# A change to a kernel

A Trainium2 kernel in Tile. Each change is traced through the code before it is run; then its result is given, and at the end why.

## The inputs

From the reference program:

~~~python
D_MODEL = 1024
BATCH = 1
SEQ = 256
DEPTH = 2
FOURIER_WIDTH = D_MODEL // 2
FOURIER_GROUPS = 4
CONV_WIDTH = D_MODEL // 2
CONV_KERNEL = 31
HEAD_DIM = 64
N_Q_HEADS = D_MODEL // HEAD_DIM
N_KV_HEADS = N_Q_HEADS // 4
WINDOW = 128
BLOCK = 128
ROPE_THETA = 10000.0
N_EXPERTS = 16
EXPERT_FF = D_MODEL
CAPACITY_FACTOR = 2
EPS = 1e-6
N_EVEN = (DEPTH + 1) // 2
N_ODD = DEPTH // 2
F32 = jnp.float32
DEPTH_2 = 1
GRID_W = 64
CTX_LEN = 256
N_MIX_GROUPS = 4
D_GROUP = D_MODEL // N_MIX_GROUPS
D_MIX = N_MIX_GROUPS * D_GROUP
A_HEADS = 4
A_QK = 32
A_V = D_GROUP // A_HEADS
Q_BLOCK = 128
ROPE_BASE = 10000.0
B_HEADS = 4
B_DIM = D_GROUP // B_HEADS
WIN_R = 8
WIN_C = 16
POOL_SIZES = (2, 4, 8, 16)
POOL_CH = D_GROUP // len(POOL_SIZES)
HY_CH = D_GROUP
HY_ORDER = 2
HY_SHORT = 3
HY_BANDS = 16
HY_EMB = 1 + 2 * HY_BANDS
HY_HIDDEN = 64
HY_SIN_FREQ = 1.0
HY_MIN_DECAY = math.log(1e-2) / 1.5
HY_MAX_DECAY = math.log(1e-2) / 0.3
N_EXPERT_GROUPS = 4
TOPK_GROUPS = 1
TOP_K = 2
def setup_inputs(seed=0):
    out = dict(first_inputs(seed))
    for name, value in second_inputs(seed + 1).items():
        if name != "x":
            out[name + "_2"] = value
    return out
def setup_inputs(seed=0):
    import zlib
    import numpy as np
    out = dict(_drawn_inputs(seed))
    spreads = {}
    factors = {'mix_norm_g': 8.0,
     'ffn_norm_g': 3.786,
     'conv_b': 3.47,
     'conv_ln_g': 8.0,
     'conv_ln_b': 8.0,
     'attn_sink': 8.0,
     'router_b': 8.0,
     'b_rpb_2': 34.04,
     'a_lambda_2': 3.678,
     'pool_scale_2': 2.865}
    for name, (base, spread) in spreads.items():
        noise = np.random.default_rng([zlib.crc32(name.encode()), seed]).standard_normal(out[name].shape)
        drawn = base * np.exp(spread * noise) if base else spread * noise
        out[name] = jnp.asarray(drawn.astype(out[name].dtype))
    for name, factor in factors.items():
        out[name] = (out[name] * factor).astype(out[name].dtype)
    return out
~~~

## The kernel

This version passes the check below. Parts that the changes do not touch are left out, as marked.

~~~python
import math
from contextlib import ExitStack, contextmanager
import numpy as np
import concourse.bass as bass
import concourse.tile as tile
from concourse import mybir
from concourse._compat import with_exitstack
F32 = mybir.dt.float32
BF16 = mybir.dt.bfloat16
I32 = mybir.dt.int32
U32 = mybir.dt.uint32
AF = mybir.ActivationFunctionType
OP = mybir.AluOpType
AX = mybir.AxisListType
PSUM = bass.MemoryType.PSUM
D = 1024
S = 256
E = 16
# ... lines 19 to 30 left out
        self.at, self.n, self.parts = {}, 0, []
# ... lines 32 to 36 left out
        self.at[name] = (self.n, w)
# ... lines 38 to 51 left out
    p.add("iota_r", np.tile(np.arange(256), (128, 1)))
# ... lines 53 to 214 left out
    for nm, w in (("fc_w_out", i["fc_w_out"][0]), ("attn_w_out", wo), ("w_out_2", i["w_out_2"][0])):
# ... lines 216 to 228 left out
        self.tiles = tiles
    def __getitem__(self, at):
        return self.tiles[at[1] // 2][(at[0], at[1] % 2) + tuple(at[2:])]
class Stream:
    def __init__(self, nc, pool, order):
        self.nc, self.pool, self.order = nc, pool, order
        self.tiles, self.freed = {}, set()
        self.issued = 0
    def pump(self):
        while self.issued < len(self.order):
# ... lines 239 to 243 left out
            for i, (key, shape) in enumerate(zip(keys, shapes)):
                v = t[:, i * SLOT:i * SLOT + int(np.prod(shape))]
                self.tiles[key] = v.rearrange("p (a b) -> p a b", a=shape[0]) if len(shape) == 2 else v
# ... lines 247 to 250 left out
    def get(self, key):
        self.pump()
        while key not in self.tiles:
            self.starved()
        return self.tiles[key]
# ... lines 256 to 258 left out
def weave(*gens):
    live = [list(g) if isinstance(g, tuple) else [g, 1] for g in gens]
    while live:
        for g in list(live):
            for _ in range(g[1]):
                try:
                    next(g[0])
# ... lines 266 to 268 left out
def run(g):
    for _ in g:
        pass
@with_exitstack
def trunk_kernel(ctx: ExitStack, tc: tile.TileContext, I: dict, O: dict):
    nc = tc.nc
    V, A, G, T = nc.vector, nc.scalar, nc.gpsimd, nc.tensor
    keep = ctx.enter_context(tc.tile_pool(name="keep", bufs=1, reuse_waits="tile"))
# ... lines 277 to 280 left out
    small = ctx.enter_context(tc.tile_pool(name="small", bufs=2))
# ... lines 282 to 287 left out
    vec = keep.tile([128, I["vec"].shape[1]], F32, name="vec")
    nc.sync.dma_start(vec, I["vec"])
    x = keep.tile([128, 2, D], F32, name="x")
# ... lines 291 to 295 left out
    def cv(name, p0=0, p1=128):
        o, w = MC.at[name]
        return cst[p0:p1, o:o + w]
# ... lines 299 to 301 left out
    ident = cv("ident")
    order = []
    def put(ap, *keys):
        if len(keys) == 1:
            order.append((keys, [ap.shape[1:]], ap))
        else:
            order.append((keys, [ap.shape[2:]] * 2, ap.rearrange("p i a b -> p (i a b)")))
# ... lines 309 to 319 left out
    def by_cols(key, cs):
        for c in cs:
            put(I[key][CHUNKS[key].index(c)], ((key, c), 0), ((key, c), 1))
    def rows_at(key, per):
        return lambda kt: st.get((key, kt // per))[:, kt % per]
    def free(key, n):
        st.done(*[(key, i) for i in range(n)])
    def experts(l, lo=0, hi=E):
# ... lines 328 to 362 left out
    for e in range(E):
        for nm in ("w1", "w3", "w2"):
# ... lines 365 to 368 left out
    for i, nm in enumerate(("c", "c2", "cx")):
        A.activation(cond[:, i], vv(nm), AF.Silu)
    both = keep.tile([128, 8, 2, 16], F32, name="cond_both")
    V.tensor_copy(both, cond[:, 1:3].rearrange("p e k -> p k e")[:, :, :, None].to_broadcast([128, 8, 2, 16]))
    ada, gqs = {}, {}
    queue_behind = []
    def ada_steps(key, cnd, bias, lo, ctx_too=False, wide=False, on_v=""):
        nm = f"{key[0]}{key[1]}"
# ... lines 377 to 381 left out
        def add_rows_(kt, w, into):
            c = cond[:, 1 if key[0] == 2 else 0, kt:kt + 1]
            for h in range(0, w.shape[-1], 1024):
# ... lines 385 to 389 left out
        def over_partitions(src, m):
            acc, n = bank(), src.shape[-1] // (128 // m)
            for q in range(128 // m):
                T.matmul(acc[m * q:m * q + m, :n], cv("ones")[:, :m], src[:, q * n:(q + 1) * n], start=True, stop=True)
            return acc
        acc = None if "s" in on_v else bank()
        for kt in range(8):
            while not st.ready((key, "ss", kt)):
                yield True
            w = st.get((key, "ss", kt))
            if acc is None:
# ... lines 401 to 410 left out
        if acc is None:
            acc = over_partitions(w0, 32)
            st.done((key, "ss", 0))
        row = small.tile([128, 512], F32, name="adrow", bufs=1)
# ... lines 415 to 436 left out
        for i in range(4):
            while not st.ready((key, "g", i)):
                yield True
            w = st.get((key, "g", i))
            for k in range(2):
                kt = 2 * i + k
                if acc is None:
# ... lines 444 to 448 left out
            if i or acc is not None:
# ... lines 450 to 452 left out
        if acc is None:
# ... lines 454 to 457 left out
    def ada_first(l, h):
        return ada_steps((l, h), lambda kt, m: cond[:, 0, kt:kt + 1].to_broadcast([128, m]), I["ada_b"][l, h], 0,
                         on_v=ON_V[l, h])
    def ada_second(h):
        if h == 0:
            cnd = lambda kt, m: both[:, kt].rearrange("p e r -> p (e r)")
        else:
            cnd = lambda kt, m: cond[:, 1, kt:kt + 1].to_broadcast([128, m])
# ... lines 466 to 468 left out
    def part(g, n):
        for _ in range(n):
            next(g)
            yield
    def fill(n=1):
        while n and fillers:
            try:
                if next(fillers[0]):
                    return True
                n -= 1
            except StopIteration:
                fillers.pop(0)
# ... lines 481 to 490 left out
    def sums(ss, b, h, src):
        junk = bank()
        A.activation(junk, src[:, b, h * 512:(h + 1) * 512], AF.Square, accum_out=ss[:, b, h:h + 1])
    def all_sums(src):
        ss = small.tile([128, 2, 2], F32, name="ss")
        for b in range(2):
            for h in range(2):
                sums(ss, b, h, src)
# ... lines 499 to 501 left out
        A.activation(spare, after, AF.Sqrt, scale=0.0)
    def inv_root(m, n=2):
        r = small.tile([128, 8], F32, name="root")[:, :n]
        t = small.tile([128, 8], F32, name="step", bufs=1)[:, :n]
# ... lines 506 to 508 left out
        V.tensor_tensor(t, t, m, op=OP.mult)
        V.scalar_tensor_tensor(r, t, 1.5, r, op0=OP.add, op1=OP.mult)
        return r
    def rstd(ss):
        r = small.tile([128, 2], F32, name="r")
        V.tensor_tensor(r, ss[:, :, 0], ss[:, :, 1], op=OP.add)
        V.tensor_scalar(r, r, 1.0 / D, EPS, op0=OP.mult, op1=OP.add)
        return inv_root(r)
    def scale_rows(n, src, r):
        V.tensor_scalar(n[:, 0], src[:, 0], r[:, 0:1], None, op0=OP.mult)
        A.activation(n[:, 1], src[:, 1], AF.Copy, scale=r[:, 1:2])
# ... lines 520 to 529 left out
    def modulate(hT, ps4, shsc):
        for d2, p in enumerate(ps4):
# ... lines 532 to 548 left out
    def gate_rows(gb, gq):
        for h in range(2):
            p = bank()
            for q in range(2):
                r = 32 * (2 * h + q)
                T.matmul(p[:, q * 256:(q + 1) * 256], ident[:, r:r + 1].to_broadcast([128, 128]), gq, start=True, stop=True)
# ... lines 555 to 560 left out
    def add_gated(acc, gb, b, h, pool, ss, tag, bufs=2):
        hs = slice(h * 512, (h + 1) * 512)
        t = pool.tile([128, 512], F32, name=tag, bufs=bufs)
        V.tensor_tensor(t, acc, gb[h], op=OP.mult)
        V.tensor_tensor(x[:, b, hs], x[:, b, hs], t, op=OP.add)
        sums(ss, b, h, x)
    def filters(spec):
        L, L2 = filter_consts(), I["fw_pack"]
        fl, fw = st.get(("fl", 0))[:, 0], st.get(("fw", 0))[:, 0]
# ... lines 570 to 574 left out
        with tc.tile_pool(name="filt", bufs=1, reuse_waits="tile") as wk:
            w3 = fc_("w3", 65)
            h = fc_("zT", 33)
            for k, w in enumerate((fc_("w1", 33), fc_("w2", 64))):
# ... lines 579 to 591 left out
            for b in range(2):
                for o in range(2):
                    p = bank()
                    T.matmul(p, h[:, b * 128:(b + 1) * 128], w3[:, o * 512:(o + 1) * 512], start=True, stop=True)
                    V.tensor_tensor(hf[:, b, o], p.rearrange("p (e c) -> p e c", e=2),
                                    dec[:, b][:, None, :].to_broadcast([128, 2, 256]), op=OP.mult)
            yield
            rn = wk.tile([128, 2, 256], F32, name="rn")
            for o in range(2):
                p = bank()
                for b in range(2):
                    sq = sd[:, o, b]
                    A.activation(sq, hf[:, b, o].rearrange("p e c -> p (e c)"), AF.Square)
                    T.matmul(p, cv("ones"), sq, start=b == 0, stop=b == 1)
# ... lines 606 to 613 left out
            for b in range(2):
                for j, op in enumerate((OP.add, OP.subtract)):
# ... lines 616 to 628 left out
    def reduce_angle(r, ang, shape, pool):
        k = pool.tile(shape, F32, name="turns", bufs=1)
        V.tensor_scalar(k, ang, 1.0 / (2 * math.pi), MAGIC, op0=OP.mult, op1=OP.add)
        V.tensor_scalar(k, k, -MAGIC, None, op0=OP.add)
        src = ang
        for c in TWO_PI:
            V.scalar_tensor_tensor(r, k, -c, src, op0=OP.mult, op1=OP.add)
            src = r
        V.tensor_scalar(r, r, PI_IN, -PI_IN, op0=OP.min, op1=OP.max)
    def mixer0():
        L0 = l0_consts()
        with tc.tile_pool(name="m0", bufs=1, reuse_waits="tile") as wk, ExitStack() as inner:
# ... lines 641 to 643 left out
            mixT = wk.tile([128, 8, S], F32, name="mixT")
# ... lines 645 to 648 left out
            tp = st.get(("tp", 0))
# ... lines 650 to 652 left out
            for dst, nm, j in ((kc[:, 0], "tc", 0), (kc[:, 1], "tc", 1), (ks[:, 0], "ts", 0), (ks[:, 1], "ts", 1), (kb, "tb0", 0)):
# ... lines 654 to 658 left out
            for _ in range(8):
                next(a00)
# ... lines 661 to 674 left out
            with tc.tile_pool(name="m0a", bufs=1, reuse_waits="tile") as wa:
                hT = wa.tile([128, 8, S], F32, name="hT")
# ... lines 677 to 686 left out
                dft = st.get(("dft", 0))
# ... lines 688 to 696 left out
            wb = inner.enter_context(tc.tile_pool(name="m0b", bufs=1, reuse_waits="tile"))
            Y = [wb.tile([128, 512], F32, name=f"Y{f}") for f in range(4)]
            for j in range(2):
                re, im = U[j], U[2 + j]
                t = wb.tile([128, 512], F32, name="yt", bufs=2)
                V.tensor_tensor(Y[j], re, kc[:, j], op=OP.mult)
                V.tensor_tensor(t, im, ks[:, j], op=OP.mult)
                V.tensor_tensor(Y[j], Y[j], t, op=OP.subtract)
                t = wb.tile([128, 512], F32, name="yt", bufs=2)
                V.tensor_tensor(Y[2 + j], im, kb if j == 0 else kc[:, 1], op=OP.mult)
                V.tensor_tensor(t, re, ks[:, j], op=OP.mult)
                V.tensor_tensor(Y[2 + j], Y[2 + j], t, op=OP.add)
            c0 = st.get(("c0", 0))
# ... lines 710 to 723 left out
            st6 = small.tile([128, 2, 6], F32, name="st6")
            mv = small.tile([128, 2, 2], F32, name="mv")
            rs = small.tile([128, 2], F32, name="rs")
            z = ug
            pc = []
            for b in range(2):
                p = bank()
                T.matmul(p, cv("ones", 0, 1), cb, start=True, stop=False)
                for f in (0, 2, 1, 3):
                    T.matmul(p, inv[:, f, b * 128:(b + 1) * 128], Y[f], start=False, stop=f == 3)
# ... lines 734 to 736 left out
            V.tensor_scalar(rs, mv[:, :, 1], EPS, None, op0=OP.add)
            rs = inv_root(rs)
            for b in range(2):
                V.tensor_scalar(z[:, b], pc[b], mv[:, b, 0:1], rs[:, b:b + 1], op0=OP.subtract, op1=OP.mult)
# ... lines 741 to 767 left out
            gb = gate_rows([wb.tile([128, 512], F32, name=f"Y{h}") for h in range(2)], gqs[0, 0])
            ss = small.tile([128, 2, 2], F32, name="ss")
# ... lines 770 to 776 left out
    def router_setup(key, rw, rb, pool):
# ... lines 778 to 780 left out
        V.tensor_tensor(w[:, :, :16], vv(rw).rearrange("p (k e) -> p k e", k=8), shsc[:, 1][:, :, None].to_broadcast([128, 8, 16]), op=OP.mult)
        p = bank()
        for kt in range(8):
            T.matmul(p[:, :16], shsc[:, 0, kt:kt + 1].to_broadcast([128, 128]), vv(rw)[:, kt * 16:kt * 16 + 16],
                     start=kt == 0, stop=kt == 7)
        bias = pool.tile([128, 16], F32, name="rbias")
        if rb is None:
# ... lines 788 to 791 left out
    def router(nT, w, bias, lg, r):
# ... lines 793 to 797 left out
        parts = small.tile([128, S], F32, name="parts", bufs=1)
        for b, copy in enumerate((V.tensor_copy, A.copy)):
            copy(parts[:, b * 128:(b + 1) * 128], p[:, b * 128:(b + 1) * 128])
        p = bank()
        for b in range(2):
            T.matmul(p[:, b * 16:b * 16 + 16], parts[:, b * 128:(b + 1) * 128], cv("sum4"), start=True, stop=True)
        for b in range(2):
            V.scalar_tensor_tensor(lg[:, b], p[:, b * 16:b * 16 + 16], r[:, b:b + 1], bias, op0=OP.mult, op1=OP.add)
        mx = small.tile([128, 2], F32, name="mx")
        V.tensor_reduce(mx, lg, axis=AX.X, op=OP.max, negate=True)
        den = small.tile([128, 2], F32, name="den")
# ... lines 809 to 811 left out
        V.tensor_tensor(lg, lg, den[:, :, None].to_broadcast([128, 2, 16]), op=OP.mult)
    def moe_ec(l, ss, side=None, last=None):
        shsc, gq = ada[l, 1], gqs[l, 1]
        with tc.tile_pool(name=f"moe{l}", bufs=1, reuse_waits="tile") as wk:
            n = wk.tile([128, 2, D], F32, name="n")
            oh = wk.tile([128, 2, 512], F32, name="oh")
            cc = wk.tile([128, 20], F32, name="cc")
            xgs = {}
            def gather(g):
                xg = xgs[g] = wk.tile([128, 8, 128], F32, name="xg", bufs=2)
                for d4 in range(2):
                    p = bank()
                    for j in range(4):
                        dt = 4 * d4 + j
                        for b in range(2):
                            T.matmul(p[:, j * 128:(j + 1) * 128], n[:, b, dt * 128:(dt + 1) * 128],
                                     oh[:, b, g * 128:(g + 1) * 128], start=b == 0, stop=b == 1)
                    for j in range(4):
                        dt = 4 * d4 + j
                        if j % 2:
                            A.activation(xg[:, dt], p[:, j * 128:(j + 1) * 128], AF.Identity,
                                         bias=shsc[:, 0, dt:dt + 1], scale=shsc[:, 1, dt:dt + 1])
                        else:
                            V.tensor_scalar(xg[:, dt], p[:, j * 128:(j + 1) * 128], shsc[:, 1, dt:dt + 1],
                                            shsc[:, 0, dt:dt + 1], op0=OP.mult, op1=OP.add)
            nT = [wk.tile([128, 8, 128], F32, name="xg", bufs=2) for _ in range(2)]
# ... lines 838 to 848 left out
            afs = [wk.tile([16, S], F32, name="hid", bufs=2) for _ in range(2)]
# ... lines 850 to 861 left out
            bd = wk.tile([128, D], F32, name="Y")[:16, :512].rearrange("p (a b) -> p a b", a=16)
            pi = bank()
            for e0, e1 in ((0, 4), (4, 16)):
                V.tensor_tensor(bd[:, e0:e1], idx[:, None, :].to_broadcast([16, e1 - e0, 32]),
                                ident[:16, e0:e1, None].to_broadcast([16, e1 - e0, 32]), op=OP.mult)
                T.matmul(pi[:, 32 * e0:32 * e1], cv("ones", 0, 16), bd[:, e0:e1].rearrange("p a b -> p (a b)"), start=True, stop=True)
                for b in range(2):
                    V.tensor_scalar(oh[:, b, 32 * e0:32 * e1], pi[:, 32 * e0:32 * e1], cv("iota_c")[:, b:b + 1], None, op0=OP.is_equal)
# ... lines 870 to 872 left out
            V.tensor_copy(rep[:, 0], vals[:, None, :].to_broadcast([16, 4, 32]))
            V.tensor_tensor(rep[:, 1], idx[:, None, :].to_broadcast([16, 4, 32]),
                            cv("m4", 0, 16).rearrange("p (a b) -> p a b", a=4), op=OP.mult)
            p = bank()
            T.matmul(p[:, 0:16], rep[:, 0].rearrange("p a b -> p (a b)"), ident[:16, :16], start=True, stop=True)
            T.matmul(p[:, 16:20], rep[:, 1].rearrange("p a b -> p (a b)"), cv("g4", 0, 16), start=True, stop=True)
            V.tensor_copy(cc, p[:, :20])
            def proj32(key, lhs):
                p = bank()
                for i in range(4):
                    w = st.get((key, i))
# ... lines 884 to 890 left out
            ss = small.tile([128, 2, 2], F32, name="ss")
            for g in range(4):
                Y = wk.tile([128, D], F32, name="Y")
                gT = wk.tile([128, S], F32, name="gT")
                V.tensor_scalar(gT, cv("iota_r"), cc[:, 16 + g:17 + g], None, op0=OP.is_equal)
                for j in range(4):
                    e = 4 * g + j
                    xg = xgs[g]
                    pg = proj32(("gate", l, e), lambda kt: xg[:, kt, 32 * j:32 * j + 32])
                    sg = wk.tile([128, 256], F32, name="sg", bufs=2)
                    A.activation(sg, pg[:, :256], AF.Silu)
                    if e == E - 1:
                        table_of_roots(sg[0:1, 0:1])
                    pu = proj32(("up", l, e), lambda kt: xg[:, kt, 32 * j:32 * j + 32])
# ... lines 905 to 912 left out
                    for q in range(4):
                        V.scalar_tensor_tensor(Y[32 * j:32 * j + 32, q * 256:(q + 1) * 256], pd[32 * q:32 * q + 32, :256],
# ... lines 915 to 917 left out
                    if j == 0 and g == 3 and last is not None:
                        fg = wk.tile([128, 2, 512], F32, name="oh")
                        g_ = I["final_norm_g"]
                        G.dma_start(fg.rearrange("p a b -> p (a b)"), bass.AP(tensor=g_.tensor, offset=g_.offset, ap=[[0, 128], [1, D]]))
                    if side and side.get(e):
                        side[e](wk)
                for b in range(2):
                    for h in range(2):
                        p = bank()
                        T.matmul(p, gT[:, b * 128:(b + 1) * 128], Y[:, h * 512:(h + 1) * 512], start=True, stop=True)
                        hs = slice(h * 512, (h + 1) * 512)
                        if g < 3 or last is None:
# ... lines 930 to 939 left out
    def rope_setup():
        pos = small.tile([128, 2], F32, name="pos")
        V.tensor_copy(pos, posi)
        ang = small.tile([128, 2, 32], F32, name="ang", bufs=1)
        for b in range(2):
            V.tensor_scalar(ang[:, b], cv("invf"), pos[:, b:b + 1], None, op0=OP.mult)
        r = small.tile([128, 2, 32], F32, name="angr", bufs=1)
        reduce_angle(r, ang, [128, 2, 32], small)
        sn = keep.tile([128, 2, 2, 32], F32, name="rsin")
        cs = keep.tile([128, 2, 32], F32, name="rcos")
# ... lines 950 to 952 left out
        V.tensor_tensor(r, r, ang, op=OP.max)
        A.activation(cs, r, AF.Sin, scale=-1.0, bias=cv("halfpi"))
# ... lines 955 to 960 left out
        return sn, cs, maskb, idb, nsink
    def mixer1(ss, rope):
        sn, cs, maskb, idb, nsink = rope
        with tc.tile_pool(name="m1", bufs=1, reuse_waits="tile") as wk:
            n = wk.tile([128, 2, D], F32, name="n")
            hT = wk.tile([128, 8, S], F32, name="hT")
            qT = wk.tile([128, 2, 4, S], F32, name="qT")
            kT = wk.tile([128, 2, S], F32, name="kT")
# ... lines 969 to 973 left out
            def rope_part(c, b, p, nh):
# ... lines 975 to 977 left out
                V.tensor_tensor(q[:, :nh].rearrange("p h u r -> p (h u) r"), p[:, :nh * 64].rearrange("p (h r) -> p h r", r=32),
                                cs[:, b][:, None, :].to_broadcast([128, 2 * nh, 32]), op=OP.mult)
                for u in range(2):
                    V.tensor_tensor(t[:, :nh, u], pv[:, :, 1 - u], sn[:, b, u][:, None, :].to_broadcast([128, nh, 32]), op=OP.mult)
# ... lines 982 to 1015 left out
            def scores(k):
# ... lines 1017 to 1024 left out
                for u in range(2):
                    T.matmul(pp[u].rearrange("p (h k) -> p h k", h=2)[:, :, out], idb,
                             maskb[:, qb, None, :].to_broadcast([128, 2, 128]), start=False, stop=True)
# ... lines 1028 to 1030 left out
                for u in range(2):
                    h0 = 4 * u + 2 * i2
                    mx = small.tile([128, 2], F32, name="amx")
                    V.tensor_reduce(mx, pp[u].rearrange("p (h k) -> p h k", h=2), axis=AX.X, op=OP.max, negate=True)
# ... lines 1035 to 1040 left out
            def values(k):
# ... lines 1042 to 1046 left out
                for u in range(2):
                    e = P.pop((k, u))
# ... lines 1049 to 1059 left out
                if i2 == 1:
                    den, nm = dens[c, qb]
                    es = small.tile([128, 8], F32, name="es")
# ... lines 1063 to 1069 left out
                    for i in range(4):
                        for u in range(2):
                            T.matmul(p[64 * u:64 * u + 64, i * 128:(i + 1) * 128],
                                     den[:, 4 * u + i:4 * u + i + 1].to_broadcast([128, 64]), ident, start=True, stop=True)
# ... lines 1074 to 1084 left out
            ss = small.tile([128, 2, 2], F32, name="ss")
# ... lines 1086 to 1094 left out
            run(project(2))
            p0 = project(0)
            next(p0), next(p0)
            turn_part(kT, 2, 0)
            run(p0)
            p1 = project(1)
            next(p1), next(p1)
            turn_q(0)
            att = attention()
            for k in range(2):
                next(att)
                next(p1)
            turn_q(1)
            for k in range(2):
                next(att)
                fill(1)
            for k in range(4):
                next(att)
                next(att)
# ... lines 1114 to 1119 left out
            run(output(1, gb))
# ... lines 1121 to 1124 left out
    def minus_lambda(lam):
        lp = small.tile([128, 2, 32], F32, name="lp", bufs=1)
        al = vv("alam").rearrange("p (a d) -> p a d", a=4)
        V.tensor_tensor(lp, al[:, 0::2], al[:, 1::2], op=OP.mult)
        l2 = small.tile([128, 2], F32, name="l2", bufs=1)
        V.tensor_reduce(l2, lp, axis=AX.X, op=OP.add)
        A.activation(l2, l2, AF.Exp)
        V.tensor_tensor(lam, l2[:, 1:2], l2[:, 0:1], op=OP.subtract)
# ... lines 1133 to 1153 left out
    def to(dst, g, scale=None):
        p = yield from g
        if scale is None:
# ... lines 1157 to 1160 left out
    def mixer2(ss, ss2, spec, hcT, kT, va, bk, bv, lam):
        hkc, hks, hkb = spec["kc"], spec["ks"], spec["kb"]
        with tc.tile_pool(name="m2", bufs=1, reuse_waits="tile") as wk:
            n = wk.tile([128, 2, D], F32, name="n")
            hT = Parts([wk.tile([128, 512], F32, name="pe", bufs=10).rearrange("p (a b) -> p a b", a=2) for _ in range(4)])
            qT = wk.tile([128, 2, S], F32, name="qT")
            bq = wk.tile([128, 2, S], F32, name="bq")
# ... lines 1168 to 1172 left out
            def temp(shape=(512,)):
                t = wk.tile([128, 512], F32, name="pe", bufs=10)
                return t if len(shape) == 1 else t.rearrange("p (a b) -> p a b", a=shape[0])
            def t4(dst, src):
                p = bank()
                for j in range(2):
                    for b in range(2):
                        T.transpose(p[:, j * 256 + b * 128:j * 256 + b * 128 + 128], src(b)[:, j * 128:(j + 1) * 128], ident)
                A.copy(dst, p.rearrange("p (j s) -> p j s", j=2))
            ms = small.tile([128, 4], F32, name="r2")
            V.tensor_tensor(ms[:, 0:2], ss[:, :, 0], ss[:, :, 1], op=OP.add)
            V.tensor_tensor(ms[:, 2:4], ss2[:, :, 0], ss2[:, :, 1], op=OP.add)
            V.tensor_scalar(ms, ms, 1.0 / D, None, op0=OP.mult)
            V.tensor_scalar(ms[:, 0:2], ms[:, 0:2], EPS, None, op0=OP.add)
            V.scalar_tensor_tensor(ms[:, 2:4], ms[:, 0:2], EPS, ms[:, 2:4], op0=OP.mult, op1=OP.add)
            rs = inv_root(ms, 4)
            r1, r2 = rs[:, 0:2], rs[:, 2:4]
# ... lines 1190 to 1193 left out
            for b in range(2):
# ... lines 1195 to 1198 left out
                ac = cv("acos").rearrange("p (b r) -> p b r", b=2)[:, b]
                asn = cv("asin").rearrange("p (b r) -> p b r", b=2)[:, b]
# ... lines 1201 to 1204 left out
                V.tensor_tensor(q.rearrange("p (h r) -> p h r", r=16), p.rearrange("p (h r) -> p h r", r=16),
                                ac[:, None, :].to_broadcast([128, 32, 16]), op=OP.mult)
                for e in range(2):
                    V.tensor_tensor(tv[:, :, e], pv[:, :, 1 - e], asn[:, None, :].to_broadcast([128, 16, 16]), op=OP.mult)
                    V.tensor_tensor(qv[:, :, e], qv[:, :, e], tv[:, :, e], op=OP.subtract if e == 0 else OP.add)
                qr.append(q)
            run(to(va[:, 2:4], toks(hT, "k", 256)))
            free(("wi", "k"), 2)
            run(to(bq, feat(hT, "q", 256), 0.125))
# ... lines 1214 to 1231 left out
            def spread(f):
                p = bank()
                for j in range(2):
                    for qb in range(2):
                        for u in range(2):
                            T.matmul(p[64 * u:64 * u + 64, j * 256 + qb * 128:j * 256 + qb * 128 + 128],
                                     f[:, qb, 2 * j + u:2 * j + u + 1].to_broadcast([128, 64]), ident, start=True, stop=True)
                return p
            steps = [(qb, j) for qb in range(2) for j in range(2)]
            def attention_a():
# ... lines 1242 to 1248 left out
                def softmax(pp, qb, j):
                    nm = small.tile([128, 4], F32, name="nm2")
                    for i in range(4):
                        V.tensor_reduce(nm[:, i:i + 1], pp[i], axis=AX.X, op=OP.max, negate=True)
                    V.tensor_scalar(nm, nm, 32 ** -0.5, None, op0=OP.mult)
                    den = small.tile([128, 4], F32, name="den2")
# ... lines 1255 to 1260 left out
                    cf = small.tile([128, 2], F32, name="cf")
# ... lines 1262 to 1266 left out
                for t in range(4):
                    softmax(scores(*steps[t]), *steps[t])
                    yield
                    attend(po, es.pop(steps[t]), va, *steps[t])
                A.copy(oa, po)
                yield
            def after_a():
# ... lines 1274 to 1277 left out
                for qb in range(2):
                    for j in range(2):
                        T.matmul(p[:, 4 * qb + 2 * j:4 * qb + 2 * j + 2], sq[:, j * 256 + qb * 128:j * 256 + qb * 128 + 128],
                                 cv("half"), start=True, stop=True)
                d8 = den0.rearrange("p b h -> p (b h)")
                s8 = small.tile([128, 8], F32, name="oss")
# ... lines 1284 to 1291 left out
            def attention_b():
                bias = st.get(("wb", 0))
# ... lines 1294 to 1303 left out
                def softmax(pp, qb, j):
                    nm = small.tile([128, 4], F32, name="nm2")
                    den = small.tile([128, 4], F32, name="den2")
                    es[qb, j] = []
                    for i in range(2):
                        at = (2 * j + i) * 384 + (2 - 2 * qb) * 64
                        V.tensor_tensor(pp[i][:, 256:], pp[i][:, 256:], bias[:, at:at + 256], op=OP.add)
                        V.tensor_reduce(nm[:, i:i + 1], pp[i], axis=AX.X, op=OP.max, negate=True)
# ... lines 1312 to 1316 left out
                for t in range(4):
# ... lines 1318 to 1320 left out
                    attend(po, es.pop(steps[t]), bv, *steps[t])
# ... lines 1322 to 1329 left out
            def short(g, j0):
                p = yield from g
                for j in range(2):
                    c = j0 + j
                    ws = vv("hsw")[:, 3 * c:3 * c + 3]
                    A.activation(hs[:, c], p[:, j], AF.Identity, bias=vv("hsb")[:, c:c + 1], scale=ws[:, 1:2])
                    V.scalar_tensor_tensor(hs[:, c, 1:], p[:, j, :255], ws[:, 0:1], hs[:, c, 1:], op0=OP.mult, op1=OP.add)
                    V.scalar_tensor_tensor(hs[:, c, :255], p[:, j, 1:], ws[:, 2:3], hs[:, c, :255], op0=OP.mult, op1=OP.add)
                yield
            def pooling():
                pm = temp((2, 256))
                mt = st.get(("pl", 0)).rearrange("p (g b t) -> p g b t", g=4, b=2)
# ... lines 1342 to 1358 left out
            def hyena():
                dft = st.get(("dft", 1))
# ... lines 1361 to 1368 left out
                def spectrum(src, o):
                    U = []
                    for h in range(2):
                        p = bank()
                        for j in range(2):
                            f = 2 * h + j
                            for b in range(2):
                                T.matmul(p[:, j * 256:(j + 1) * 256], fwd[:, b, f * 128:(f + 1) * 128], src[:, b], start=b == 0, stop=b == 1)
# ... lines 1377 to 1382 left out
                    V.tensor_tensor(re, re, t, op=OP.subtract)
# ... lines 1384 to 1391 left out
                Y = yield from spectrum(tok[:, 0], 0)
# ... lines 1393 to 1395 left out
                for b in range(2):
                    for f in range(4):
                        T.matmul(p[:, b * 256:(b + 1) * 256], inv[:, f, b * 128:(b + 1) * 128], Y[f], start=f == 0, stop=f == 3)
                V.tensor_tensor(tok[:, 1], tok[:, 1], p.rearrange("p (b c) -> p b c", b=2), op=OP.mult)
                yield
                Y = yield from spectrum(tok[:, 1], 1)
                yield
                p = bank()
                for j in range(2):
                    for f in range(4):
                        T.matmul(p[:, j * 256:(j + 1) * 256], Y[f][:, j * 128:(j + 1) * 128], inv[:, f], start=f == 0, stop=f == 3)
# ... lines 1407 to 1424 left out
            ss = small.tile([128, 2, 2], F32, name="ss")
# ... lines 1426 to 1437 left out
    def moe2(ss):
        shsc = ada[2, 1]
        with tc.tile_pool(name="moe2", bufs=1, reuse_waits="tile") as wk:
            n = wk.tile([128, 2, D], F32, name="n")
            rank = wk.tile([128, 2, 16], F32, name="rank")
            gates = wk.tile([128, 2, 16], F32, name="gates")
            cnt = wk.tile([128, 16], F32, name="cnt")
            fg = wk.tile([128, D], F32, name="fg2")
            g_ = I["final_g_2"]
            G.dma_start(fg, bass.AP(tensor=g_.tensor, offset=g_.offset, ap=[[0, 128], [1, D]]))
            sc = wk.tile([128, 2, 16], F32, name="sc")
            nT = [wk.tile([128, 8, 128], F32, name="xg", bufs=2) for _ in range(2)]
# ... lines 1450 to 1454 left out
            den = small.tile([128, 2], F32, name="den")
            sel = wk.tile([128, 2, 16], F32, name="sel")
            V.tensor_tensor(sel, sc, vv("rb2")[:, None, :].to_broadcast([128, 2, 16]), op=OP.add)
# ... lines 1458 to 1464 left out
            V.tensor_reduce(gs[:, :, 0:4], pr.rearrange("p (b g) i -> p b g i", b=2), axis=AX.X, op=OP.max)
# ... lines 1466 to 1469 left out
            em = wk.tile([128, 2, 16], F32, name="em2")
            et = wk.tile([128, 2, 16], F32, name="et2")
            def first_of(k):
                return ixf[:, :, k:k + 1].to_broadcast([128, 2, 16])
# ... lines 1474 to 1480 left out
            V.tensor_tensor(em, cv("grp")[:, None, :].to_broadcast([128, 2, 16]), first_of(0), op=OP.is_equal)
            V.tensor_scalar(et, em, -1.0, -NEG, op0=OP.add, op1=OP.mult)
            V.tensor_tensor(em, em, sel, op=OP.mult)
            V.tensor_tensor(em, em, et, op=OP.add)
            order_of(em)
            it2 = cv("iota_r")[:, None, :16].to_broadcast([128, 2, 16])
            V.tensor_tensor(one, it2, first_of(0), op=OP.is_equal)
            V.tensor_tensor(et, it2, first_of(1), op=OP.is_equal)
            V.tensor_tensor(one, one, et, op=OP.add)
            p = bank()
            T.matmul(p[:, 0:16], cv("tri"), one[:, 0], start=True, stop=True)
            T.matmul(p[:, 16:32], cv("ones"), one[:, 0], start=True, stop=False)
            T.matmul(p[:, 16:32], cv("tri"), one[:, 1], start=False, stop=True)
            T.matmul(p[:, 32:48], cv("ones"), one[:, 0], start=True, stop=False)
            T.matmul(p[:, 32:48], cv("ones"), one[:, 1], start=False, stop=True)
            V.scalar_tensor_tensor(rank.rearrange("p b e -> p (b e)"), p[:, :32], 1.0, one.rearrange("p b e -> p (b e)"),
                                   op0=OP.add, op1=OP.mult)
            V.tensor_scalar(rank, rank, -1.0, None, op0=OP.add)
            V.tensor_copy(cnt, p[:, 32:48])
            V.tensor_tensor(gates, sc, one, op=OP.mult)
            V.tensor_reduce(den, gates, axis=AX.X, op=OP.add)
            V.reciprocal(den, den)
            V.tensor_tensor(gates, gates, den[:, :, None].to_broadcast([128, 2, 16]), op=OP.mult)
            ssf = small.tile([128, 2, 2], F32, name="ss")
            tail = []
            @contextmanager
            def in_turn():
                with ExitStack() as held:
                    if tail:
                        held.enter_context(tc.issue_after(tail[-1].ins))
                    yield
            def scatter(sT, Y, k):
                for b in range(2):
                    for h in range(2):
                        p = bank()
                        last = T.matmul(p, sT[:k, b * 128:(b + 1) * 128], Y[:k, h * 512:(h + 1) * 512], start=True, stop=True)
                        V.tensor_tensor(x[:, b, h * 512:(h + 1) * 512], x[:, b, h * 512:(h + 1) * 512], p, op=OP.add)
                return last
            def place(name, shape):
                return wk.tile(shape, F32, name=name, bufs=2)
            def take(cols_, t, w=64):
                m = w * len(cols_)
                oh = t["oh"] = place("oh", [128, 2, 128])
                xg = t["xg"] = place("xg", [128, 8, 128])
                it = cv("iota_r")[:, :w]
                for b in range(2):
                    for i, (sl, _) in enumerate(cols_):
                        V.tensor_scalar(oh[:, b, w * i:w * i + w], it, sl[:, b:b + 1], None, op0=OP.is_equal)
                for d4 in range(2):
                    p = bank()
                    for j in range(4):
                        dt = 4 * d4 + j
                        for b in range(2):
                            last = T.matmul(p[:, j * 128:j * 128 + m], n[:, b, dt * 128:(dt + 1) * 128], oh[:, b, :m], start=b == 0, stop=b == 1)
                    for j in range(4):
                        dt = 4 * d4 + j
                        if j % 2:
                            A.activation(xg[:, dt, :m], p[:, j * 128:j * 128 + m], AF.Identity,
                                         bias=shsc[:, 0, dt:dt + 1], scale=shsc[:, 1, dt:dt + 1])
                        else:
                            V.tensor_scalar(xg[:, dt, :m], p[:, j * 128:j * 128 + m], shsc[:, 1, dt:dt + 1],
                                            shsc[:, 0, dt:dt + 1], op0=OP.mult, op1=OP.add)
                return last
            def way_back(cols_, t, w=64):
                m = w * len(cols_)
                og, sT = place("ohg", [128, 2, 128]), place("sT", [128, S])
                t["sT"] = sT
                it = cv("iota_r")[:, :w]
                for b in range(2):
                    for i, (sl, gt) in enumerate(cols_):
                        t["last"] = V.tensor_scalar(og[:, b, w * i:w * i + w], it, sl[:, b:b + 1], gt[:, b:b + 1],
                                            op0=OP.is_equal, op1=OP.mult)
                p = bank()
                for b in range(2):
                    last = T.transpose(p[:m, b * 128:(b + 1) * 128], og[:, b, :m], ident)
                A.copy(sT[:m], p[:m, :256])
                return last
            def mlp(e, t, i, get=None):
                c, xg, last = slice(64 * i, 64 * i + 64), t["xg"], None
                rows = [slice(64 * h, 64 * h + 64) for h in range(2)]
                weights = get or (lambda nm: [st.get(((nm, e), k)) for k in range(2)])
                def up(nm):
                    w = weights(nm)
                    p = bank("u", 3)
                    for kt in range(8):
                        for h in range(2):
                            last = T.matmul(p[rows[h], :256], xg[:, kt, c], w[kt // 4][:, kt % 4, h * 256:(h + 1) * 256], start=kt == 0, stop=kt == 7)
                    if get is None:
                        free((nm, e), 2)
                    return p, last
                pg, last = up("w1")
                sg = wk.tile([128, 256], F32, name="sg", bufs=2)
                A.activation(sg, pg[:, :256], AF.Silu)
                yield last
                pu, last = up("w3")
                hid = wk.tile([128, 256], F32, name="hid", bufs=2)
                V.tensor_tensor(hid, pu[:, :256], sg, op=OP.mult)
                yield last
                pt = bank()
                for j in range(2):
# ... lines 1581 to 1587 stand in the diff
                pd = bank()
                for kt in range(4):
                    for h in range(2):
                        last = T.matmul(pd[rows[h]], hidT[:, kt % 2, rows[kt // 2]], w[kt // 2][:, kt % 2, h * 512:(h + 1) * 512], start=kt == 0, stop=kt == 3)
                if get is None:
                    free(("w2", e), 2)
                gq2 = gqs[2, 1]
                if "Y" not in t:
                    t["Y"] = place("Y", [128, D])
                for h in range(2):
                    V.tensor_tensor(t["Y"][c, h * 512:(h + 1) * 512], pd[rows[h]], gq2[rows[h]], op=OP.mult)
                yield last
            keys = wk.tile([128, 3, 16], F32, name="keys")
            top = small.tile([128, 8], F32, name="top")
            at = wk.tile([128, 8], F32, name="jobat")
# ... lines 1603 to 1609 stand in the diff
                    t = ring.tile([128, 2 * SLOT], F32, name="w")
                    v = I[f"moe_{nm}_2"].rearrange("e p i k n -> p e (i k n)")
# ... lines 1612 to 1631 stand in the diff
                    job(j)
                    jobs(j + 1)
            def both_of(e0):
                return [(rank[:, :, e], gates[:, :, e]) for e in (e0, e0 + 1)]
            banks.close()
            pair_ps.append(ctx.enter_context(tc.tile_pool(name="ps2", bufs=5, space=PSUM)))
            ts = {0: {}}
            take(both_of(0), ts[0])
            way_back(both_of(0), ts[0])
            queue_behind.append(ts[0]["last"])
            fill(99)
            for k in range(3):
                V.scalar_tensor_tensor(keys[:, k], cnt, 64.5 + 64 * k, cv("iota_r")[:, 256 - 48 + 16 * k:256 - 32 + 16 * k], op0=OP.is_gt, op1=OP.mult)
            V.max(top, keys.rearrange("p k e -> p (k e)"))
            V.tensor_scalar(at, top, 0.0, None, op0=OP.is_gt)
            V.tensor_reduce(jk[:, 0:1], at, axis=AX.X, op=OP.add)
            V.tensor_copy(ji[:, 8:9], jk[0:1, 0:1])
            V.tensor_scalar(je, top, 224.0, None, op0=OP.is_ge)
            V.scalar_tensor_tensor(jk, top, 240.0, je, op0=OP.is_ge, op1=OP.add)
            V.tensor_scalar(je, top, -208.0, None, op0=OP.add)
            V.scalar_tensor_tensor(je, jk, -16.0, je, op0=OP.mult, op1=OP.add)
            V.tensor_scalar(je, je, 0.0, 15.0, op0=OP.max, op1=OP.min)
            V.tensor_scalar(jk, jk, 64.0, 64.0, op0=OP.mult, op1=OP.add)
            V.tensor_copy(ji[:, 0:8], je[0:1])
            n_jobs = nc.values_load(ji[0:1, 8:9], engines=ENGINES + (mybir.EngineType.SP,), min_val=0, max_val=JOBS,
                                    skip_runtime_bounds_check_because="a count of keys")
            prev = iter(())
            def turn_of(f):
                with in_turn():
# ... lines 1661 to 1681 stand in the diff
                    sums(ssf, b, h, x)
                    (V if b else G).tensor_tensor(n[:, b, hs], x[:, b, hs], fg[:, hs], op=OP.mult)
            r = rstd(ssf)
            for b in range(2):
                for h in range(2):
                    hs = slice(h * 512, (h + 1) * 512)
                    if h:
                        A.activation(n[:, b, hs], n[:, b, hs], AF.Copy, scale=r[:, b:b + 1])
                    else:
                        V.tensor_scalar(n[:, b, hs], n[:, b, hs], r[:, b:b + 1], None, op0=OP.mult)
                    (nc.sync if h else A).dma_start(O["out"].rearrange("o (b p) d -> p (o b) d", p=128)[:, b, hs], n[:, b, hs])
    spec = dict(kc=keep.tile([128, 2, 512], F32, name="hkc"), ks=keep.tile([128, 2, 512], F32, name="hks"),
                kb=keep.tile([128, 512], F32, name="hkb"))
    a10 = ada_first(1, 0)
    ss = mixer0()
    fill_until(lambda: (0, 1) in ada)
    fl = []
    def filter_part(n):
        def f(wk):
            if not fl:
                fl.append(filters(spec))
            for _ in range(n):
                next(fl[0])
# ... lines 1705 to 1709 left out
    with tc.tile_pool(name="pre2", bufs=1, reuse_waits="tile") as pre:
        hcT = pre.tile([128, 8, S], F32, name="hcT")
# ... lines 1712 to 1724 left out
        def context_a(wk):
            run(to(kT[:, :, :256], feat(hcT, "k", 0)))
            run(to(va[:, 0:2], toks(hcT, "k", 256)))
        def context_b(wk):
            run(to(bk[:, :, :256], feat(hcT, 2, 0)))
            run(to(bv[:, 0:2], toks(hcT, 2, 256)))
        ss2 = small.tile([128, 2, 2], F32, name="ss2")
# ... lines 1732 to 1752 left out
def kernel(**inputs):
# ... lines 1754 to 1757 left out
    ins, sent = dict(packs), {}
    for name, a in arrays.items():
        sent[f"in_{name}_dram"] = a
        ins[name] = nc.dram_tensor(f"in_{name}_dram", a.shape, mybir.dt.from_np(a.dtype), kind="ExternalInput").ap()
    out = nc.dram_tensor("out_0_dram", (1, S, D), F32, kind="ExternalOutput").ap()
# ... lines 1763 to 1766 left out
~~~

## The check

Each version is built for the chip and then run in the instruction-level simulator with its race detector on. The run must end, and the outputs must be finite and agree with the reference within bounds. A version can fail by a data race, a semaphore race, a deadlock, NaN or inf, wrong values, a read of memory that it has not written, or a refusal by the build. The simulator fills memory that was never written with NaN and refuses most reads of bytes that still belong to an earlier tile. Tile gives a tile its slot at its first write; tiles of one tag take their slots in the order in which the code first writes them, while other ready work may be reordered; a deadlock over slots is found when the kernel is built.

## Change 1, to the kernel above

~~~diff
--- before.py
+++ after.py
@@ -1581,7 +1581,7 @@
                     last = T.transpose(pt[:, j * 128:(j + 1) * 128], hid[:, j * 128:(j + 1) * 128], ident)
                 hidT = wk.tile([128, 2, 128], F32, name="hidT", bufs=2)
                 A.copy(hidT, pt[:, :256])
-                if e in (E - 1, None):
+                if e is None:
                     table_of_roots(hidT[0:1, 0, 0:1])
                 yield last
                 w = weights("w2")
@@ -1603,7 +1603,17 @@
             jk = wk.tile([128, 8], F32, name="jobk")
             je = wk.tile([128, 8], F32, name="jobe")
             ji = wk.tile([1, 16], I32, name="jobi")
-            def job(j):
+            def job_slots(j):
+                rs = small.tile([128, 2, 2], F32, name="jobrs")
+                oe = small.tile([128, 16], F32, name="em")
+                both_ = wk.tile([128, 2, 2, 16], F32, name="jobsel")
+                V.tensor_scalar(oe, cv("iota_r")[:, :16], je[:, j:j + 1], None, op0=OP.is_equal)
+                for k, src in enumerate((rank, gates)):
+                    V.tensor_tensor(both_[:, k], src, oe[:, None, :].to_broadcast([128, 2, 16]), op=OP.mult)
+                    V.tensor_reduce(rs[:, k], both_[:, k], axis=AX.X, op=OP.add)
+                V.tensor_scalar(rs[:, 0], rs[:, 0], jk[:, j:j + 1], None, op0=OP.subtract)
+                return [(rs[:, 0], rs[:, 1])]
+            def job_weights(j):
                 e = nc.values_load(ji[0:1, j:j + 1], engines=(mybir.EngineType.SP,), min_val=0, max_val=15,
                                    skip_runtime_bounds_check_because="held between 0 and 15 above")
                 def load(nm):
@@ -1612,20 +1622,15 @@
                     nc.sync.dma_start(t, v[:, bass.ds(e, 1)].rearrange("p e n -> p (e n)"))
                     return [w.rearrange("p (a b) -> p a b", a=2 if nm == "w2" else 4) for w in (t[:, :SLOT], t[:, SLOT:])]
                 ws = {nm: load(nm) for nm in ("w1", "w3", "w2")}
-                t = {}
-                rs = small.tile([128, 2, 2], F32, name="jobrs")
-                oe = small.tile([128, 16], F32, name="em")
-                both_ = wk.tile([128, 2, 2, 16], F32, name="jobsel")
-                V.tensor_scalar(oe, cv("iota_r")[:, :16], je[:, j:j + 1], None, op0=OP.is_equal)
-                for k, src in enumerate((rank, gates)):
-                    V.tensor_tensor(both_[:, k], src, oe[:, None, :].to_broadcast([128, 2, 16]), op=OP.mult)
-                    V.tensor_reduce(rs[:, k], both_[:, k], axis=AX.X, op=OP.add)
-                V.tensor_scalar(rs[:, 0], rs[:, 0], jk[:, j:j + 1], None, op0=OP.subtract)
-                take([(rs[:, 0], rs[:, 1])], t)
-                way_back([(rs[:, 0], rs[:, 1])], t)
-                run(mlp(None, t, 0, lambda nm: ws[nm]))
+                return lambda nm: ws[nm]
+            def job(j):
+                ws, t = job_weights(j), {}
+                cs = job_slots(j)
+                take(cs, t)
+                way_back(cs, t)
+                run(mlp(None, t, 0, ws))
                 scatter(t["sT"], t["Y"], 64)
-            def jobs(j=0):
+            def jobs(j=1):
                 if j == JOBS:
                     return
                 with tc.If(n_jobs > j):
@@ -1661,21 +1666,29 @@
                     last = f()
                 if last is not None:
                     tail.append(last)
+            first_job = job_slots(0)
             for e in range(E + 1):
-                cur = mlp(e, ts[e // 2], e % 2) if e < E else iter(())
+                cur = mlp(e, ts[e // 2], e % 2) if e < E else mlp(None, ts[E // 2], 0, first_ws)
                 for g in (cur, prev, cur, prev):
                     turn_of(lambda: next(g, None))
-                if e % 2 == 0:
-                    if e + 2 < E:
-                        ts[e // 2 + 1] = {}
-                        turn_of(lambda: take(both_of(e + 2), ts[e // 2 + 1]))
+                if e % 2 == 0 and e < E:
+                    t2 = ts[e // 2 + 1] = {}
+                    cs = both_of(e + 2) if e + 2 < E else first_job
+                    turn_of(lambda: take(cs, t2))
                     if e:
                         t = ts.pop(e // 2 - 1)
                         turn_of(lambda: scatter(t["sT"], t["Y"], 128))
-                    if e + 2 < E:
-                        turn_of(lambda: way_back(both_of(e + 2), ts[e // 2 + 1]))
+                    turn_of(lambda: way_back(cs, t2))
+                    if e + 2 == E:
+                        first_ws = job_weights(0)
                 prev = cur
+            turn_of(lambda: next(prev))
+            t = ts.pop(E // 2 - 1)
+            turn_of(lambda: scatter(t["sT"], t["Y"], 128))
+            turn_of(lambda: next(prev))
             jobs()
+            t = ts.pop(E // 2)
+            scatter(t["sT"], t["Y"], 64)
             for b in range(2):
                 for h in range(2):
                     hs = slice(h * 512, (h + 1) * 512)
~~~

### Trace

1. The diff, in order.
- `mlp`: `if e in (E - 1, None)` becomes `if e is None`. It touches the reader of `hidT[0:1, 0, 0:1]` and whatever `table_of_roots` writes.
- `job_slots(j)`: new function, the old selection code. Tags `jobrs` and `em` (pool `small`) and `jobsel` (pool `wk`); it reads `je`, `jk`, `rank`, `gates`.
- `job_weights(j)`: new function, `values_load` on SP and three `ring` tiles of tag `w`. `job(j)` is rebuilt from both.
- `jobs(j=1)`: job 0 is no longer under an `If`.
- Loop: `first_job = job_slots(0)` precedes it. Trip e = 16 now runs `mlp(None, ts[8], 0, first_ws)`, and trip 14 makes `ts[8]` and `first_ws`.
- After the loop: two further turns of `prev`, the scatter of `ts[7]` between them, then `jobs()`, then the scatter of `ts[8]`.

2. Generator counts. `mlp` yields four times: after `pg`, after `hid`, after the copy into `hidT`, and after `t["Y"]`. Each trip calls `(cur, prev, cur, prev)`, so an expert runs phases 1 and 2 as `cur` and phases 3 and 4 one trip later.
- e = 0: `prev` is `iter(())` and gives None.
- e = 15: expert 15 runs phases 1, 2; expert 14 runs 3, 4.
- e = 16: the job runs 1, 2; expert 15 runs 3, 4.
- After it, `next(prev)` twice runs the job's 3 and 4. Neither call lacks a yield, so no StopIteration escapes.

3. The `ts` indices. e = 0 makes `ts[1]` from `both_of(2)`. e = 2 makes `ts[2]` and pops `ts[0]`, whose expert 1 finished phase 4 in the same trip. e = 12 makes `ts[7]` from `both_of(14)`. e = 14 makes `ts[8]` from `first_job`, pops `ts[6]`, and binds `first_ws`. e = 16 skips the block through `e < E`, so `ts[7]` stays for the pop after the loop; expert 15's Y rows 64–127 were written in trip 16. The lambdas run inside `turn_of` at once, so late binding of `cs`, `t2` and `t` does no harm.

4. Does job 0 give correct values with no job present? All `keys` are then 0, so `top[0]` is 0, `je` is −208 held to 0, and `jk` is 0·64+64 = 64. Expert 0 has at most 64 tokens, its ranks run −1 to 63, and after the subtraction they run −65 to −1. `is_equal` against 0..63 never matches, so `oh` and `ohg` are zero. `xg` is then the shift alone, Y is finite, `sT` is zero, and the scatter adds 0. With one or more jobs, `top[0]` and its 64-row part are what the old job 0 used.

5. Are all bytes of `ts[8]` that are read also written? `first_job` has one entry, so m = 64. `take` writes `oh[:, b, :64]` and `xg[:, dt, :64]`; the matmuls read just these, and `mlp` with i = 0 reads `xg[:, kt, 0:64]`. `way_back` writes `og[:, b, :64]` and `sT[:64]`. Phase 4 writes `Y[0:64]` in both halves, and the final scatter reads `sT[:64]` and `Y[:64]`. `hid` and `hidT` are written on 128 partitions, since `rows` covers both 64s. Nothing unwritten is read.

6. Two-slot tags in the loop. At e = 14, `xg` for `ts[8]` needs the slot of `ts[6]`, whose last reader was expert 13's phase 2 in trip 13. `sT` needs the slot of `ts[6]`, read by `scatter`, which precedes `way_back` in the turn order. Y of `ts[8]` is first written in the last `next(prev)`; the Y of `ts[6]` was scattered in trip 14. No turn waits on a later turn.

7. Is a cycle possible where `sT` and Y of `ts[8]` stay live over the `If` blocks? Their reader is the scatter after `jobs()`. Each job needs one slot of `oh`, `xg`, `ohg`, `sT` and Y; one of two remains for `sT` and Y. Job 1 takes it, its own scatter in its block is the last read, and job 2, nested after it, takes it again. Strict rotation would hand job 2 the held slot, but slots are allocated from a free pool. Reuse from a parent block to a nested one is needed anyway by `jobsel`, a tag with one buffer. The question closes without a cycle.

8. Ring tiles out of the stream's order. After the four turns of trip 14, the stream tiles still unread are 14's w2 and 15's w1, w3 and w2. The ring's buffer count and the rest of `pump` are left out. With four or more slots and all four issued, the job's tiles follow them and wait for readers in trip 15 at the latest. Should 15's w2 be issued last in a three-slot ring, the job's w1, w3 and w2 take the slots of 14's w2, 15's w1 and 15's w3. 15's w2 then needs the job's w1 read, which is the first turn of trip 16, while expert 15's phase 4 is the fourth. That order also has no cycle. The job's w2 is read after the loop, and no stream tile that the printed lines require waits on it in those two cases.

9. Is the early register load ordered? `ji[0:1, 0:1]` is written by `V.tensor_copy(ji[:, 0:8], je[0:1])` before the loop, and Tile tracks that write to the SP read. `je` is held to 0..15, so `bass.ds(e, 1)` stays inside the 16 experts even without a job. The DMA moves one row of 2·SLOT per partition into a tile of that shape, issued from `nc.sync`. The Trainium skill's DMA page requires a completion wait for such a consumer; the tiles are ordinary Tile operands, so their matmuls get it.

10. `first_job` lives from before the loop to `way_back` at e = 14. `jobrs` has two slots and its next tile is job 1's, so the values survive. `em` and `jobsel` have their last reads inside `job_slots`. `rank` and `gates` are complete before `ts[0]` is taken and are not rewritten later.

11. TensorE ordering. `issue_after(tail[-1].ins)` ties each turn to the earlier one on its engine. `job_slots` and `job_weights` issue no matmul. The last scatter stands outside `turn_of`, but reads `sT` and Y through tracked tiles. Its adds into `x` follow the jobs' adds by the dependency on `x`, and `sums(ssf, ...)` follows those. PSUM comes from `bank()` with groups opened and closed as before; two live tiles never share a bank, so no collision arises from the new interleaving.

12. `table_of_roots` now runs in job 0's phase 3, after expert 15's Silu and the job's own Silu. Later jobs load Silu again. The Trainium skill's ScalarE page says the compiler places a load before each activation that needs one, so only time is affected. `hidT[0:1, 0, 0:1]` is written by the preceding `A.copy`.

13. `n` is read by the job gathers and overwritten by the final `tensor_tensor` on V or G; that write follows the tracked reads in code order. The sum into `x` changes order only by fp32 rounding.

14. Weighing: no fault was found in steps 2–13. The riskiest new accesses are the job's three ring tiles issued in trip 14 amid the stream, and the Y and `sT` held across the `If` blocks. The first closes on the turn order `(cur, prev, cur, prev)`, with the ring's size unseen; the second closes on each job's own `scatter(t["sT"], t["Y"], 64)` before `jobs(j + 1)`. The forecast is a pass, with a slot deadlock as the residual risk.

Verdict before the run: it passes the check (chance of passing: 84 in 100).

### Result

The version deadlocked.

~~~text
DeadlockException: Deadlock detected!
Tile sT_8934 (needed by I-8884, BassTileConditionalBlock from kernel.py::1636) is waiting for a slot of tag 'sT' (without tag= or offset=, a tile's tag is its name) of pool 'moe2' (bufs=2); only 1 of that tag's slots is held (by sT_8729), but this control-flow block can't start until as many are free as its body uses.
If the tiles on a line above must be live at the same time, raise bufs= for their tag or give some of them another tag.
  line 1776, in kernel: with tile.TileContext(nc) as tc:
~~~

## Trying a fix

The message says that the `If` block cannot start until as many `sT` slots are free as its body uses. Of two, `sT_8729` holds one. The body of `tc.If(n_jobs > j)` runs `job(j)` and then the nested `jobs(j + 1)`, so, with `JOBS` above 2, it likely uses both. The held tile is the `sT` of `ts[8]`: it is written by `way_back` in trip 14, and its only reader is the `scatter` that the change put after `jobs()`. That scatter's add into `x` follows the jobs' adds, so block and scatter wait for each other. Step 7 counted slots job by job, not for the whole block. The `Y` of `ts[8]` is held likewise. A repair must read both before the block; a third buffer would only spend space.

~~~diff
--- before.py
+++ after.py
@@ -1687,7 +1687,7 @@
             turn_of(lambda: scatter(t["sT"], t["Y"], 128))
             turn_of(lambda: next(prev))
-            jobs()
             t = ts.pop(E // 2)
             scatter(t["sT"], t["Y"], 64)
+            jobs()
             for b in range(2):
                 for h in range(2):
~~~

The scatter of job 0 now follows phase 4, which writes its `Y`, and precedes the block. Both `sT` slots and both `Y` slots can then be free without anything that the block holds back. No tile or buffer is added, and job 0 stays outside the `If` and inside the turns. The sum into `x` changes order only by rounding. What remains is a later fault that the deadlock hid, such as a ring tile or the early register load. Chance of passing: 87 in 100.

The patched version passed the check.

The run confirms that scattering `ts[8]` before the blocks cures the fault; it was not run on a chip. The scatter can no longer follow the jobs; job 0 stays outside the `If`. The `scatter`'s matmuls, not its "add into `x`", read `sT`. "must read both before the block" is too strong: separate tags for the held `sT` and `Y` could also serve. The message offers more buffers as well, so that a third "would only spend space" is not shown; it was not tried. The value of `JOBS` is not printed, but the message bears out that the body needs both slots: one was free and did not suffice, and each job makes one `sT`.

## Why change 1 failed

The rule comes from the message and from `tc.If` being scheduled as one unit: the block's whole demand has to be free at its start. The held `sT` is released by the final scatter's matmuls. These write tiles from `bank()`, which the jobs call too, and tiles of one tag are first written in code order. If those tiles share a tag, the scatter's matmuls cannot go ahead of the block (the body of `bank` is not printed). Before the change every pair was scattered before `jobs()`, and job 0 ran inside the `If`.

On a chip. The build stops while the instructions are being ordered, so no program exists and nothing reaches a chip.

The trace in hindsight. Step 7 went wrong. It saw that `sT` and `Y` of `ts[8]` live over the blocks, then counted as if slots were handed out job by job inside: "one of two remains for `sT` and Y. Job 1 takes it". It assumed that, because an inner job's release could serve the next while the block ran, one free slot was enough for the block to start.

The `jobsel` comparison did not settle the question: its earlier tile has its last read inside `job_slots`, so nothing holds that one slot when the block starts. The printed code showed the case: `bufs=2` in `place`, `jobs(j + 1)` under the `If`, and a scatter placed after `jobs()`.

Step 14 repeated the false closure, "each job's own `scatter(t["sT"], t["Y"], 64)`". The values that steps 4 and 5 derive hold, and the patched version's pass agrees with them. Step 8's ring question rests on unprinted lines, but the pass shows that the ring brings no deadlock in the patched version.

To carry over. When a change keeps a tile live across a `tc.If` whose body, nested blocks included, uses the same tag, count the slots the whole body needs against those free before it starts. Jobs inside the block may share a slot, as they must for `jobsel`, but the block does not start until the slots that its body uses are free.
